# PSUM-resident index, packed-gate and iota operands for the Vector engine's one-hot builds in the PEER gate rounds

A Trainium2 kernel in raw Bass, reviewed for correctness before it was run.

## The reference

~~~python
import jax, jax.numpy as jnp
from jax import lax
import numpy as np
D_MODEL = 1024
BATCH = 1
SEQ = 256
DEPTH = 2
N_A_LAYERS = DEPTH // 2
N_B_LAYERS = DEPTH - N_A_LAYERS
CHUNK = 128
A_EXPAND = 2
A_WIDTH = A_EXPAND * D_MODEL
A_GROUPS = 16
A_GROUP_DIM = A_WIDTH // A_GROUPS
HEAD_DIM = 64
N_Q_HEADS = D_MODEL // HEAD_DIM
N_KV_HEADS = max(1, N_Q_HEADS // 8)
Q_PER_KV = N_Q_HEADS // N_KV_HEADS
B_WIDTH = N_Q_HEADS * HEAD_DIM
KV_WIDTH = N_KV_HEADS * HEAD_DIM
WINDOW = 128
ROPE_THETA = 10000.0
EPS = 1e-5
def rms_norm(x, g):
    xf = x.astype(jnp.float32)
    y = xf * lax.rsqrt(jnp.mean(xf * xf, axis=-1, keepdims=True) + EPS) * g.astype(jnp.float32)
    return y.astype(x.dtype)
def layer_norm(x, g, b):
    xf = x.astype(jnp.float32)
    mu = jnp.mean(xf, axis=-1, keepdims=True)
    xc = xf - mu
    var = jnp.mean(xc * xc, axis=-1, keepdims=True)
    y = xc * lax.rsqrt(var + EPS) * g.astype(jnp.float32) + b.astype(jnp.float32)
    return y.astype(x.dtype)
def rotary(x, pos):
    dh = x.shape[-1]
    inv_freq = ROPE_THETA ** (-jnp.arange(0, dh, 2, dtype=jnp.float32) / dh)
    ang = pos[:, None] * inv_freq[None, :]
    cos = jnp.cos(ang)[None, :, None, :].astype(x.dtype)
    sin = jnp.sin(ang)[None, :, None, :].astype(x.dtype)
    x1, x2 = jnp.split(x, 2, axis=-1)
    return jnp.concatenate([x1 * cos - x2 * sin, x2 * cos + x1 * sin], axis=-1)
def band(t):
    b, s, h, d = t.shape
    blk = t.reshape(b, s // CHUNK, CHUNK, h, d)
    prev = jnp.concatenate([jnp.zeros_like(blk[:, :1]), blk[:, :-1]], axis=1)
    return jnp.concatenate([prev, blk], axis=2)
def gmlp_mixer(h, w_in, ln_g, ln_b, ws, bs, w_out):
    b, s, _ = h.shape
    nc = s // CHUNK
    z = h @ w_in
    u, v, g = jnp.split(z, 3, axis=-1)
    v = layer_norm(v, ln_g, ln_b)
    v = v.reshape(b, nc, CHUNK, A_GROUPS, A_GROUP_DIM)
    causal = jnp.tril(jnp.ones((CHUNK, CHUNK), dtype=bool))
    wsm = jnp.where(causal[None], ws, jnp.zeros_like(ws)).astype(v.dtype)
    sv = jnp.einsum('gts,bcsgd->bctgd', wsm, v) + bs.T[:, :, None].astype(v.dtype)
    sv = sv.reshape(b, s, A_WIDTH)
    y = u * sv * jax.nn.silu(g)
    return y @ w_out
def swa_mixer(h, k_band, v_band, pos, w_in, b_q, sinks, w_out):
    b, s, _ = h.shape
    nb = s // CHUNK
    z = h @ w_in
    q, g = jnp.split(z, 2, axis=-1)
    q = (q + b_q).reshape(b, s, N_Q_HEADS, HEAD_DIM)
    q = rotary(q, pos).reshape(b, nb, CHUNK, N_KV_HEADS, Q_PER_KV, HEAD_DIM)
    scores = jnp.einsum('bnqhrd,bnkhd->bnhrqk', q, k_band).astype(jnp.float32) * (HEAD_DIM ** -0.5)
    qi = jnp.arange(CHUNK)[:, None]
    kj = jnp.arange(2 * CHUNK)[None, :]
    rel = kj - CHUNK - qi
    in_window = (rel <= 0) & (rel > -WINDOW)
    key_valid = (jnp.arange(nb)[:, None] * CHUNK + jnp.arange(2 * CHUNK)[None, :] - CHUNK) >= 0
    mask = in_window[None] & key_valid[:, None, :]
    scores = jnp.where(mask[None, :, None, None], scores, -jnp.inf)
    sink = sinks.astype(jnp.float32).reshape(N_KV_HEADS, Q_PER_KV)[None, None, :, :, None, None]
    m = jnp.maximum(jnp.max(scores, axis=-1, keepdims=True), sink)
    p = jnp.exp(scores - m)
    denom = jnp.sum(p, axis=-1, keepdims=True) + jnp.exp(sink - m)
    p = (p / denom).astype(v_band.dtype)
    o = jnp.einsum('bnhrqk,bnkhd->bnqhrd', p, v_band).reshape(b, s, B_WIDTH)
    y = o * jax.nn.silu(g)
    return y @ w_out
def first_inputs(seed: int = 0) -> dict:
    key = jax.random.key(seed)
    ks = jax.random.split(key, 20)
    f32 = jnp.float32
    nrm = lambda k, shp, sc: jax.random.normal(k, shp, f32) * sc
    return {
        "x": nrm(ks[0], (BATCH, SEQ, D_MODEL), 1.0),
        "a_norm_g": 1.0 + nrm(ks[1], (N_A_LAYERS, D_MODEL), 0.02),
        "a_w_in": nrm(ks[2], (N_A_LAYERS, D_MODEL, 3 * A_WIDTH), D_MODEL ** -0.5),
        "a_ln_g": 1.0 + nrm(ks[3], (N_A_LAYERS, A_WIDTH), 0.02),
        "a_ln_b": nrm(ks[4], (N_A_LAYERS, A_WIDTH), 0.02),
        "a_ws": nrm(ks[5], (N_A_LAYERS, A_GROUPS, CHUNK, CHUNK), 0.5 * CHUNK ** -0.5),
        "a_bs": 1.0 + nrm(ks[6], (N_A_LAYERS, A_GROUPS, CHUNK), 0.02),
        "a_w_out": nrm(ks[7], (N_A_LAYERS, A_WIDTH, D_MODEL), 0.5 * A_WIDTH ** -0.5),
        "kv_norm_g": 1.0 + nrm(ks[8], (D_MODEL,), 0.02),
        "w_kv": nrm(ks[9], (D_MODEL, 2 * KV_WIDTH), D_MODEL ** -0.5),
        "b_kv": nrm(ks[10], (2 * KV_WIDTH,), 0.02),
        "b_norm_g": 1.0 + nrm(ks[11], (N_B_LAYERS, D_MODEL), 0.02),
        "b_w_in": nrm(ks[12], (N_B_LAYERS, D_MODEL, 2 * B_WIDTH), D_MODEL ** -0.5),
        "b_bq": nrm(ks[13], (N_B_LAYERS, B_WIDTH), 0.02),
        "b_sinks": nrm(ks[14], (N_B_LAYERS, N_Q_HEADS), 1.0),
        "b_w_out": nrm(ks[15], (N_B_LAYERS, B_WIDTH, D_MODEL), B_WIDTH ** -0.5),
        "final_norm_g": 1.0 + nrm(ks[16], (D_MODEL,), 0.02),
    }
def first_block(x, a_norm_g, a_w_in, a_ln_g, a_ln_b, a_ws, a_bs, a_w_out, kv_norm_g, w_kv, b_kv,
              b_norm_g, b_w_in, b_bq, b_sinks, b_w_out, final_norm_g):
    b, s, _ = x.shape
    pos = jnp.arange(s, dtype=jnp.float32)
    h = x
    k_band = None
    v_band = None
    for l in range(DEPTH):
        if l < N_A_LAYERS:
            i = l
            h = h + gmlp_mixer(rms_norm(h, a_norm_g[i]), a_w_in[i], a_ln_g[i], a_ln_b[i],
                               a_ws[i], a_bs[i], a_w_out[i])
        else:
            if l == N_A_LAYERS:
                kv = rms_norm(h, kv_norm_g) @ w_kv + b_kv
                k, v = jnp.split(kv, 2, axis=-1)
                k = rotary(k.reshape(b, s, N_KV_HEADS, HEAD_DIM), pos)
                v = v.reshape(b, s, N_KV_HEADS, HEAD_DIM)
                k_band = band(k)
                v_band = band(v)
            i = l - N_A_LAYERS
            h = h + swa_mixer(rms_norm(h, b_norm_g[i]), k_band, v_band, pos,
                              b_w_in[i], b_bq[i], b_sinks[i], b_w_out[i])
    return rms_norm(h, final_norm_g)
DEPTH_2 = 1
N_HEADS_NA = 8
N_HEADS_DIL = 8
D_NA = N_HEADS_NA * HEAD_DIM
D_DIL = N_HEADS_DIL * HEAD_DIM
D_MIX = D_NA + D_DIL
GRID_W = 64
NA_ROWS_MAX = 8
NA_COLS = 16
DIL_CONFIGS = ((128, 1), (512, 4), (2048, 16))
Q_BLOCK = 128
PEER_HEADS = 8
PEER_NKEYS = 128
PEER_N = PEER_NKEYS * PEER_NKEYS
PEER_DKEY = 256
PEER_TOPK = 16
PEER_TOKEN_BLOCK = 128
EPS_2 = 1e-6
def rmsnorm(x, g):
    xf = x.astype(jnp.float32)
    y = xf * lax.rsqrt(jnp.mean(xf * xf, axis=-1, keepdims=True) + EPS_2)
    return (y * g.astype(jnp.float32)).astype(x.dtype)
def alibi_slopes(n):
    return (2.0 ** (-8.0 * (np.arange(n) + 1) / n)).astype(np.float32)
def na_index(seq):
    rows = seq // GRID_W
    wr = min(NA_ROWS_MAX, rows)
    t = np.arange(seq)
    r, c = t // GRID_W, t % GRID_W
    r0 = np.clip(r - wr // 2, 0, rows - wr)
    c0 = np.clip(c - NA_COLS // 2, 0, GRID_W - NA_COLS)
    kr = r0[:, None, None] + np.arange(wr)[None, :, None]
    kc = c0[:, None, None] + np.arange(NA_COLS)[None, None, :]
    shape = (seq, wr, NA_COLS)
    idx = np.broadcast_to(kr * GRID_W + kc, shape).reshape(seq, -1)
    dr = np.broadcast_to(kr - r[:, None, None] + NA_ROWS_MAX - 1, shape).reshape(seq, -1)
    dc = np.broadcast_to(kc - c[:, None, None] + NA_COLS - 1, shape).reshape(seq, -1)
    return idx.astype(np.int32), dr.astype(np.int32), dc.astype(np.int32)
def dilated_index(seq, window, dilation):
    half = window // (2 * dilation)
    off = dilation * np.arange(-half, half + 1)
    pos = np.arange(seq)[:, None] + off[None, :]
    valid = (pos >= 0) & (pos < seq)
    idx = np.clip(pos, 0, seq - 1).astype(np.int32)
    return idx, valid, np.abs(off).astype(np.float32)
def gathered_attention(q, k, v, idx, bias, valid):
    B, H, S, hd = q.shape
    nblk = S // Q_BLOCK
    K = idx.shape[-1]
    scale = hd ** -0.5
    q_blocks = jnp.moveaxis(q.reshape(B, H, nblk, Q_BLOCK, hd), 2, 0)
    idx_blocks = idx.reshape(nblk, Q_BLOCK, K)
    bias_blocks = jnp.moveaxis(bias.reshape(H, nblk, Q_BLOCK, K), 1, 0)
    valid_blocks = valid.reshape(nblk, Q_BLOCK, K)
    def block(args):
        qb, ib, bb, mb = args
        kg = jnp.take(k, ib, axis=2)
        vg = jnp.take(v, ib, axis=2)
        s = jnp.einsum('bhqd,bhqkd->bhqk', qb, kg, preferred_element_type=jnp.float32) * scale + bb
        s = jnp.where(mb, s, -jnp.inf)
        lse = jax.nn.logsumexp(s, axis=-1)
        p = jnp.exp(s - lse[..., None])
        o = jnp.einsum('bhqk,bhqkd->bhqd', p.astype(v.dtype), vg)
        return o, lse
    o, lse = lax.map(block, (q_blocks, idx_blocks, bias_blocks, valid_blocks))
    o = jnp.moveaxis(o, 0, 2).reshape(B, H, S, hd)
    lse = jnp.moveaxis(lse, 0, 2).reshape(B, H, S)
    return o, lse
def peer(h, wq, subkeys, u_tab, v_tab):
    B, S, D = h.shape
    T = B * S
    hf = h.reshape(T, D)
    q = (hf @ wq).reshape(T, PEER_HEADS, 2, PEER_DKEY // 2)
    sc = jnp.einsum('thpd,pnd->thpn', q, subkeys, preferred_element_type=jnp.float32)
    top_v, top_i = lax.top_k(sc, PEER_TOPK)
    cand_v = (top_v[:, :, 0, :, None] + top_v[:, :, 1, None, :]).reshape(T, PEER_HEADS, -1)
    cand_id = (top_i[:, :, 0, :, None] * PEER_NKEYS + top_i[:, :, 1, None, :]).reshape(T, PEER_HEADS, -1)
    best_v, best_j = lax.top_k(cand_v, PEER_TOPK)
    ids = jnp.take_along_axis(cand_id, best_j, axis=-1)
    gates = jax.nn.softmax(best_v, axis=-1)
    E = PEER_HEADS * PEER_TOPK
    nblk = T // PEER_TOKEN_BLOCK
    x_blocks = hf.reshape(nblk, PEER_TOKEN_BLOCK, D)
    id_blocks = ids.reshape(nblk, PEER_TOKEN_BLOCK, E)
    g_blocks = gates.reshape(nblk, PEER_TOKEN_BLOCK, E)
    def block(args):
        xb, ib, gb = args
        ub = jnp.take(u_tab, ib, axis=0)
        a = jnp.einsum('td,ted->te', xb, ub, preferred_element_type=jnp.float32)
        w = gb * jax.nn.gelu(a, approximate=False)
        vb = jnp.take(v_tab, ib, axis=0)
        return jnp.einsum('te,ted->td', w.astype(vb.dtype), vb)
    y = lax.map(block, (x_blocks, id_blocks, g_blocks))
    return y.reshape(B, S, D)
def second_inputs(seed: int = 0) -> dict:
    key = jax.random.key(seed)
    ks = jax.random.split(key, 16)
    f32 = jnp.float32
    L, D = DEPTH_2, D_MODEL
    def nrm(k, shape, std):
        return jax.random.normal(k, shape, f32) * std
    return {
        "x": nrm(ks[0], (BATCH, SEQ, D), 1.0),
        "c": nrm(ks[1], (BATCH, D), 1.0),
        "ada_w": nrm(ks[2], (L, D, 6 * D), 0.5 * D ** -0.5),
        "ada_b": nrm(ks[3], (L, 6 * D), 0.01),
        "norm1_g": 1.0 + nrm(ks[4], (L, D), 0.02),
        "w_in": nrm(ks[5], (L, D, 3 * D_MIX), D ** -0.5),
        "na_rpb": nrm(ks[6], (L, N_HEADS_NA, 2 * NA_ROWS_MAX - 1, 2 * NA_COLS - 1), 0.1),
        "out_norm_na_g": 1.0 + nrm(ks[7], (L, D_NA), 0.02),
        "out_norm_dil_g": 1.0 + nrm(ks[8], (L, D_DIL), 0.02),
        "w_out": nrm(ks[9], (L, D_MIX, D), D_MIX ** -0.5),
        "norm2_g": 1.0 + nrm(ks[10], (L, D), 0.02),
        "peer_wq": nrm(ks[11], (L, D, PEER_HEADS * PEER_DKEY), D ** -0.5),
        "peer_subkeys": nrm(ks[12], (L, 2, PEER_NKEYS, PEER_DKEY // 2), (PEER_DKEY // 2) ** -0.5),
        "peer_u": nrm(ks[13], (L, PEER_N, D), D ** -0.5),
        "peer_v": nrm(ks[14], (L, PEER_N, D), 1.0),
        "final_g": 1.0 + nrm(ks[15], (D,), 0.02),
    }
def second_block(x, c, ada_w, ada_b, norm1_g, w_in, na_rpb, out_norm_na_g, out_norm_dil_g,
              w_out, norm2_g, peer_wq, peer_subkeys, peer_u, peer_v, final_g):
    B, S, D = x.shape
    na_idx_np, na_dr, na_dc = na_index(S)
    na_idx = jnp.asarray(na_idx_np)
    na_valid = jnp.ones(na_idx_np.shape, dtype=bool)
    slopes = alibi_slopes(N_HEADS_DIL)
    dil_tables = []
    for (window, dilation) in DIL_CONFIGS:
        idx_np, valid_np, dist = dilated_index(S, window, dilation)
        bias = np.broadcast_to((-slopes[:, None] * dist[None, :])[:, None, :],
                               (N_HEADS_DIL, S, idx_np.shape[1]))
        dil_tables.append((jnp.asarray(idx_np), jnp.asarray(np.ascontiguousarray(bias)), jnp.asarray(valid_np)))
    def heads(t, n):
        return t.reshape(B, S, n, HEAD_DIM).transpose(0, 2, 1, 3)
    def merge(t):
        return t.transpose(0, 2, 1, 3).reshape(B, S, -1)
    for l in range(DEPTH_2):
        mod = jax.nn.silu(c) @ ada_w[l] + ada_b[l]
        sh1, sc1, g1, sh2, sc2, g2 = jnp.split(mod[:, None, :], 6, axis=-1)
        h = rmsnorm(x, norm1_g[l]) * (1.0 + sc1) + sh1
        proj = h @ w_in[l]
        qa, ka, va, qd, kd, vd = jnp.split(
            proj, [D_NA, 2 * D_NA, 3 * D_NA, 3 * D_NA + D_DIL, 3 * D_NA + 2 * D_DIL], axis=-1)
        na_bias = na_rpb[l][:, na_dr, na_dc].astype(jnp.float32)
        o_na, _ = gathered_attention(heads(qa, N_HEADS_NA), heads(ka, N_HEADS_NA),
                                     heads(va, N_HEADS_NA), na_idx, na_bias, na_valid)
        qdh, kdh, vdh = heads(qd, N_HEADS_DIL), heads(kd, N_HEADS_DIL), heads(vd, N_HEADS_DIL)
        outs, lses = [], []
        for (idx_d, bias_d, valid_d) in dil_tables:
            o_i, lse_i = gathered_attention(qdh, kdh, vdh, idx_d, bias_d, valid_d)
            outs.append(o_i.astype(jnp.float32))
            lses.append(lse_i)
        alpha = jax.nn.softmax(jnp.stack(lses, 0), axis=0)
        o_dil = jnp.einsum('nbhs,nbhsd->bhsd', alpha, jnp.stack(outs, 0)).astype(x.dtype)
        y = jnp.concatenate([rmsnorm(merge(o_na), out_norm_na_g[l]),
                             rmsnorm(merge(o_dil), out_norm_dil_g[l])], axis=-1) @ w_out[l]
        x = x + g1 * y
        h2 = rmsnorm(x, norm2_g[l]) * (1.0 + sc2) + sh2
        x = x + g2 * peer(h2, peer_wq[l], peer_subkeys[l], peer_u[l], peer_v[l])
    return rmsnorm(x, final_g)
def setup_inputs(seed=0):
    out = dict(first_inputs(seed))
    for name, value in second_inputs(seed + 1).items():
        if name != "x":
            out[name + "_2"] = value
    return out
def reference(
    x, a_norm_g, a_w_in, a_ln_g, a_ln_b, a_ws, a_bs, a_w_out, kv_norm_g, w_kv, b_kv, b_norm_g,
    b_w_in, b_bq, b_sinks, b_w_out, final_norm_g, c_2, ada_w_2, ada_b_2, norm1_g_2, w_in_2,
    na_rpb_2, out_norm_na_g_2, out_norm_dil_g_2, w_out_2, norm2_g_2, peer_wq_2, peer_subkeys_2,
    peer_u_2, peer_v_2, final_g_2,
):
    x = first_block(
        x, a_norm_g, a_w_in, a_ln_g, a_ln_b, a_ws, a_bs, a_w_out, kv_norm_g, w_kv, b_kv,
        b_norm_g, b_w_in, b_bq, b_sinks, b_w_out, final_norm_g,
    )
    return second_block(
        x, c_2, ada_w_2, ada_b_2, norm1_g_2, w_in_2, na_rpb_2, out_norm_na_g_2,
        out_norm_dil_g_2, w_out_2, norm2_g_2, peer_wq_2, peer_subkeys_2, peer_u_2, peer_v_2,
        final_g_2,
    )
_drawn_inputs = setup_inputs
def setup_inputs(seed=0):
    import zlib
    import numpy as np
    out = dict(_drawn_inputs(seed))
    spreads = {}
    factors = {'a_norm_g': 2.884,
     'a_ln_g': 7.664,
     'a_ln_b': 7.675,
     'a_bs': 3.901,
     'kv_norm_g': 5.844,
     'b_kv': 2.689,
     'b_norm_g': 5.599,
     'b_bq': 6.683,
     'b_sinks': 2.951,
     'norm1_g_2': 3.843,
     'na_rpb_2': 2.723,
     'out_norm_na_g_2': 60.495,
     'out_norm_dil_g_2': 57.524,
     'final_g_2': 22.632,
     'norm2_g_2': 15.012}
    for name, (base, spread) in spreads.items():
        noise = np.random.default_rng([zlib.crc32(name.encode()), seed]).standard_normal(out[name].shape)
        drawn = base * np.exp(spread * noise) if base else spread * noise
        out[name] = __import__('jax').numpy.asarray(drawn.astype(out[name].dtype))
    for name, factor in factors.items():
        out[name] = (out[name] * factor).astype(out[name].dtype)
    return out
~~~

## The kernel before

This version passed the check below.

Parts that the change does not touch are left out, as marked.

~~~python
from contextlib import ExitStack
import numpy as np
import concourse.bass as bass
from concourse import mybir
F32 = mybir.dt.float32
F32R = mybir.dt.float32r
F16 = mybir.dt.float16
U32 = mybir.dt.uint32
I32 = mybir.dt.int32
ALU = mybir.AluOpType
ACT = mybir.ActivationFunctionType
AX_X = mybir.AxisListType.X
P = 128
T = 256
NT = T // P
D = 1024
KC = D // P
CW = KC * P
AW = 2048
AG = AW // P
HD = 64
NPAIR = 8
NMOD = 6 * D // P
NK = 128
PH = 8
TOPK = 16
NEG = -1e30
EPS_A = 1e-5
EPS_B = 1e-6
RING = 4
C_V, C_UG = 0, AG
C_AOUT = C_UG + 2 * AG
C_KV = C_AOUT + 2 * KC
C_QG = C_KV + 2
C_BOUT = C_QG + 2 * NPAIR
C_V2 = C_BOUT + KC
C_QK = C_V2 + KC
C_COUT = C_QK + 2 * NPAIR
C_WQ = C_COUT + KC
TOP = 24
EARLY = TOP + T // 8
C_U = C_WQ + 2 * PH
C_V1 = C_U + EARLY
C_UV = C_V1 + EARLY
LATE = NK - EARLY
NCHUNK = C_UV + 2 * LATE
assert C_WQ % RING == 2 and EARLY % RING == 0 and C_UV % RING == 2
V_AG, V_KG, V_BG, V_BQ, V_BK, V_N1, V_N2 = 0, 8, 16, 24, 32, 33, 41
V_ADAB, V_OG = 49, 49 + NMOD
V_FG = V_OG + 8
NVEC = V_FG + 8
V_BV = NVEC
ROWS = [TOPK // (a + 1) for a in range(TOPK)]
STARTS = [sum(ROWS[:a]) for a in range(TOPK)]
NCAND = sum(ROWS)
GATE_SCALE = 2.0 ** 15
def qg_chunk(m):
    return C_QG + 2 * m - (m < 2)
def qk_chunk(m):
    return C_QK + 2 * m - (m < 2)
def v2_chunk(n):
    return C_V2 + n if n < 7 else C_QK + 3
VB_CHUNK = C_QG + 3
class Chain:
    def __init__(self, eng, sem):
        self.eng, self.sem, self.n = eng, sem, 0
    def mark(self, ins):
        self.n += 1
        ins.then_inc(self.sem, 1)
        return self.n
    def after(self, n):
        self.eng.wait_ge(self.sem, n)
    def __call__(self, ins):
        self.after(self.mark(ins))
def up(c, g=None, per=1):
    return c if g is None else g * per + c
def tiles(view, c, g=None, per=1, width=1):
    if g is None:
        return view[:, c:c + width]
    n = view.shape[1] // per * per
    grouped = view[:, 0:n].rearrange("p (g j) n -> p g j n", j=per)
    return grouped[:, bass.ds(g + c // per, 1), c % per:c % per + width].rearrange("p a j n -> p (a j) n")
def column(view, c, g=None, per=1):
    if g is None:
        return view[:, c:c + 1]
    n = view.shape[1] // per * per
    return view[:, 0:n].rearrange("p (g j) -> p g j", j=per)[:, bass.ds(g + c // per, 1), c % per]
def two_block_kernel(nc, stream, xT, vecs, cI, cB, rows, wsT, adaT, att_bias, skT, spill, out):
    with ExitStack() as ctx:
        def sb(name, shape, dt=F32):
            return ctx.enter_context(nc.sbuf_tensor(name, shape, dt))
        def sem(name):
            return ctx.enter_context(nc.semaphore(name))
        raw = sb("raw", [P, RING, CW])
        WH = sb("WH", [P, RING, CW], F32R)
        WL = sb("WL", [P, RING, CW], F32R)
        X1 = sb("X1", [P, 2, KC, T], F32R)
        X1H, X1L = X1[:, 0], X1[:, 1]
        idio = sb("idio", [P, 2 * P])
        ident, iota = idio[:, 0:P], idio[:, P:2 * P]
        ones = sb("ones", [P, P])
        vec = sb("vec", [P, NVEC + 1])
        small = sb("small", [P, 168])
        tmp = [sb(f"tmp{i}", [P, T]) for i in range(6)]
        base_wv = nc.sbuf_base
        wvH = sb("wvH", [P, 2, T], F32R)
        wvL = sb("wvL", [P, 2, T], F32R)
        hot_more = sb("hot_more", [P, 6 * NK])
        base = nc.sbuf_base
        A = sb("A", [P, NK, T])
        assert nc.lookup_mloc(A).addr == base and nc.lookup_mloc(wvH).addr == base_wv
        base_hot = nc.lookup_mloc(tmp[3]).addr
        firstH, firstL = (nc.alloc_sbuf_tensor_at(name, [P, 2, P], F32R, offset=nc.lookup_mloc(t).addr)
                          for name, t in (("firstH", tmp[0]), ("firstL", tmp[1])))
        O1 = nc.alloc_sbuf_tensor_at("O1", [P, 8, NK], F32, offset=base_hot)
        O2a = nc.alloc_sbuf_tensor_at("O2a", [P, 4, NK], F16, offset=base_hot + 8 * NK * 4)
        gate_w = nc.alloc_sbuf_tensor_at("gate_w", [P, T], F32, offset=base_hot + 10 * NK * 4)
        O2b = nc.alloc_sbuf_tensor_at("O2b", [P, 2, 4, NK], F16, offset=base_hot + 12 * NK * 4)
        i1_w = nc.alloc_sbuf_tensor_at("i1_w", [P, T], F32, offset=base_hot + 16 * NK * 4)
        gate_h = gate_w[:, :].bitcast(F16).rearrange("p (t x) -> p t x", x=2)
        assert base_hot + 20 * NK * 4 <= base
        lastH, lastL = (nc.alloc_sbuf_tensor_at(name, [P, T], F32R, offset=nc.lookup_mloc(hot_more).addr + i * T * 4)
                        for i, name in enumerate(("lastH", "lastL")))
        def at(name, kib, shape, dt=F32):
            off = int(kib * 1024)
            assert off + int(np.prod(shape[1:])) * 4 <= T * NK * 4, name
            return nc.alloc_sbuf_tensor_at(name, shape, dt, offset=base + off)
        x = at("x", 0, [P, KC, T])
        uR = at("uR", 8, [P, 2, T])
        X2H = at("X2H", 8, [P, KC, T], F32R)
        X2L = at("X2L", 16, [P, KC, T], F32R)
        XGH = at("XGH", 8, [P, KC, T + 2], F32R)
        XGL = at("XGL", 16.25, [P, KC, T + 2], F32R)
        vF = at("vF", 32, [P, KC, T + 2])
        YH = at("YH", 24, [P, AG, T], F32R)
        YL = at("YL", 40, [P, AG, T], F32R)
        ada = at("ada", 56, [P, 2, D])
        cb = at("cb", 64, [P, D])
        V = at("V", 68, [P, NT, AW])
        sq0 = at("sq0", 24, [P, KC, T])
        xg0 = at("xg0", 32, [P, KC, T])
        lng = at("lng", 84, [P, AG, P])
        lnb = at("lnb", 92, [P, AG, P])
        ws = at("ws", 100, [P, AG, P])
        bsb = at("bsb", 108, [P, AG, P])
        cBt = at("cBt", 116, [P, 8 * P])
        perm, cosT, sinT = cBt[:, 0:P], cBt[:, P:3 * P], cBt[:, 3 * P:5 * P]
        mask = cBt[:, 5 * P:8 * P]
        R = at("R", 120.5, [P, 2, T])
        nm = at("nm", 122.5, [P, T])
        nt = at("nt", 123.5, [P, T])
        vst = at("vst", 124.5, [P, NT, 8, 6])
        sinkb = at("sinkb", 125, [P, NPAIR, 4])
        minus_sink = at("minus_sink", 125.25, [P, NPAIR, 4])
        vs = at("vs", 125.75, [P, 2, T])
        sgate = at("sgate", 68, [P, NPAIR, T])
        oT = at("oT", 68, [P, NPAIR, T])
        s = at("s", 76, [P, 4, T])
        pr = at("pr", 80, [P, 4, T])
        pT = at("pT", 84, [P, 2, 4, P])
        qs = at("qs", 88, [P, 2, T])
        qb = at("qb", 90, [P, 2, T])
        first_mean = qb[:, 1, :]
        ks = at("ks", 92, [P, 2, T])
        vB = at("vB", 94, [P, NT, P])
        on = at("on", 95, [P, NT, P])
        t3 = at("t3", 96, [P, 2, T])
        gr2 = at("gr2", 98, [P, 2, T])
        th = at("th", 100, [P, 2, T])
        s_h, pr_h = (a.rearrange("p (h t) k -> p h (t k)", h=2) for a in (s[:, :, :], pr[:, :, :]))
        F = at("F", 68, [P, KC, T])
        FY = at("FY", 76, [P, KC, T])
        bias = at("bias", 100, [P, 2, 4 * T])
        vC = at("vC", 108, [P, NT, D])
        below = at("below", TOP, [P, NT * PH, TOPK, NCAND], I32)
        qt = at("qt", 68, [P, 2, T])
        sc = at("sc", 70, [P, 2, NT, NK])
        v16 = at("v16", 72, [P, NT, 2 * PH, TOPK])
        i16 = at("i16", 74, [P, NT, 2 * PH, TOPK], U32)
        cand = at("cand", 76, [P, NT * PH, NCAND])
        cid = at("cid", 79.5, [P, NT * PH, NCAND])
        best = at("best", 83, [P, NT * PH, TOPK])
        pos = at("pos", 84, [P, NT * PH, TOPK], U32)
        i1 = at("i1", 87, [P, NT * PH, TOPK])
        i2 = at("i2", 88, [P, NT * PH, TOPK])
        sk = at("sk", 99, [P, 2, NK])
        sc2 = at("sc2", 90, [P, NT, NK])
        g2b = at("g2b", 92, [P, D])
        diags = at("diags", 100, [P, KC, P])
        zsum = at("zsum", 91.5, [P, NT * PH])
        xtok = at("xtok", 108, [P, NT, D])
        xt2 = at("xt2", 0, [P, NT, D])
        g2r = at("g2r", 8, [P, D])
        fgr = at("fgr", 12, [P, D])
        yo = at("yo", 16, [P, NT, D])
        unread = at("unread", 32, [P, NT, D])
        sqf = at("sqf", 24, [P, NT, D])
        modT, mod = small[:, 0:NMOD], small[:, NMOD:2 * NMOD]
        s1, s2 = small[:, 96:104], small[:, 104:112]
        rtok = small[:, 112:116]
        mx, negm, dsk = small[:, 116:120], small[:, 120:124], small[:, 124:128]
        small_es = small[:, 128:136].rearrange("p (a k) -> p a k", a=2)
        small_den = small[:, 136:144].rearrange("p (a k) -> p a k", a=2)
        small_rc = small[:, 144:152].rearrange("p (a k) -> p a k", a=2)
        mv = small[:, 152:156]
        rstd, st0, st1 = small[:, 156:158], small[:, 158:160], small[:, 160:162]
        st2, fsum = small[:, 162:163], small[:, 163:166]
        ps = ctx.enter_context(nc.psum_tensor("ps", [P, 8, 512], F32))
        gate_l, i1_l, i2_l = ps[:, 2, 0:T], ps[:, 2, T:2 * T], ps[:, 3, 0:T]
        v_second = ps[:, 4, 0:T].rearrange("p (r k) -> p r k", k=TOPK)
        i_second = ps[:, 4, T:2 * T].rearrange("p (r k) -> p r k", k=TOPK)
        place_key = ps[:, 5, 0:T].rearrange("p (r k) -> p r k", k=TOPK)
        first_u = ps[:, 6, 0:T].bitcast(U32).rearrange("p (r k) -> p r k", k=TOPK)
        second_u = ps[:, 6, T:2 * T].bitcast(U32).rearrange("p (r k) -> p r k", k=TOPK)
        raw_in = [sem(f"raw_in{i}") for i in range(RING)]
        h_done, l_done, chunk_done = sem("h_done"), sem("l_done"), sem("chunk_done")
        vec_in, c_in, a_in, b_in, sk_in = sem("vec_in"), sem("c_in"), sem("a_in"), sem("b_in"), sem("sk_in")
        x_in = [sem(f"x_in{i}") for i in range(2)]
        first_in = [sem(f"first_in{i}") for i in range(2)]
        half_high, half_low = sem("half_high"), sem("half_low")
        ada_in = [sem(f"ada_in{i}") for i in range(2)]
        bias_in = [sem(f"bias_in{i}") for i in range(2)]
        ada_used = sem("ada_used")
        dve_link, act_link = sem("dve_link"), sem("act_link")
        sum_ready, psn_ready, m_ready, root_ready, r_ready = (
            sem("sum_ready"), sem("psn_ready"), sem("m_ready"), sem("root_ready"), sem("r_ready"))
        rt_ready, rtok_ready, add_ready = sem("rt_ready"), sem("rtok_ready"), sem("add_ready")
        ones_ready, cb_ready = sem("ones_ready"), sem("cb_ready")
        pt_first, spread_out = sem("pt_first"), sem("spread_out")
        gate_high, gate_low, i1_copied = sem("gate_high"), sem("gate_low"), sem("i1_copied")
        sq_ready, sacc_done, x_ready, xr_ready = sem("sq_ready"), sem("sacc_done"), sem("x_ready"), sem("xr_ready")
        xg_ready, xh_ready, xl_ready = sem("xg_ready"), sem("xh_ready"), sem("xl_ready")
        yf_ready, yh_ready, yl_ready = sem("yf_ready"), sem("yh_ready"), sem("yl_ready")
        v_out, st_done = sem("v_out"), sem("st_done")
        ln_m, ln_root, xhat_ready = sem("ln_m"), sem("ln_root"), sem("xhat_ready")
        ws_ready, vs_ready, sv_mm = sem("ws_ready"), sem("vs_ready"), sem("sv_mm")
        ur_ready, th_ready = sem("ur_ready"), sem("th_ready")
        gr_ready, sg_ready, svb_ready = sem("gr_ready"), sem("sg_ready"), sem("svb_ready")
        k_ready, v_ready = sem("k_ready"), sem("v_ready")
        vt_ready, vt_mm, vf_ready, sink_ready = sem("vt_ready"), sem("vt_mm"), sem("vf_ready"), sem("sink_ready")
        shift_high, shift_low, near_ready = sem("shift_high"), sem("shift_low"), sem("near_ready")
        qb_ready, rope_mm, rope_s, rope_c, q_ready = (
            sem("qb_ready"), sem("rope_mm"), sem("rope_s"), sem("rope_c"), sem("q_ready"))
        s_mm, s_ready, mx_ready, negm_ready, dsk_ready = (
            sem("s_mm"), sem("s_ready"), sem("mx_ready"), sem("negm_ready"), sem("dsk_ready"))
        p_ready, es_ready, den_ready, rc_ready = sem("p_ready"), sem("es_ready"), sem("den_ready"), sem("rc_ready")
        pt_mm, pt_ready, o_mm, on_ready, ot_mm, ot_done = (
            sem("pt_mm"), sem("pt_ready"), sem("o_mm"), sem("on_ready"), sem("ot_mm"), sem("ot_done"))
        gate_ready = sem("gate_ready")
        qt_ready, sc_mm, sc_ready, sc_used = sem("qt_ready"), sem("sc_mm"), sem("sc_ready"), sem("sc_used")
        tr_mm, spill_done = sem("tr_mm"), sem("spill_done")
        lists_ready, lt_mm, lt_ready, exp_in, exp_ready = (
            sem("lists_ready"), sem("lt_mm"), sem("lt_ready"), sem("exp_in"), sem("exp_ready"))
        hot2_ready = [sem(f"hot2_ready{i}") for i in range(2)]
        gm_ready, prod_ready = sem("gm_ready"), sem("prod_ready")
        dist_ready, dist2_ready = sem("dist_ready"), sem("dist2_ready")
        hot_ready, gate_mm, gate_out = sem("hot_ready"), sem("gate_mm"), sem("gate_out")
        half_ready, pre_ready, gelu_ready, w_ready, wh_ready, wl_ready = (
            sem("half_ready"), sem("pre_ready"), sem("gelu_ready"), sem("w_ready"), sem("wh_ready"), sem("wl_ready"))
        z_ready, first_out = sem("z_ready"), sem("first_out")
        token_done, first_high, first_low = sem("token_done"), sem("first_high"), sem("first_low")
        fin_in, fy_ready, fsum_ready, out_ready, out_done = (
            sem("fin_in"), sem("fy_ready"), sem("fsum_ready"), sem("out_ready"), sem("out_done"))
        ada_sum, ln_r, t_ready, mxs_ready = sem("ada_sum"), sem("ln_r"), sem("t_ready"), sem("mxs_ready")
        vg_ready, mg_ready, acc_clear, diag_ready = (
            sem("vg_ready"), sem("mg_ready"), sem("acc_clear"), sem("diag_ready"))
        gained_out = ([t3[:, 0, :], t3[:, 1, :], gr2[:, 0, :], vB[:, :, :].rearrange("p t d -> p (t d)")]
                      + [FY[:, n, :] for n in range(4, KC)])
        block = ctx.enter_context(nc.Block())
        @block.sync
        def _(sp):
            def load(c, g=None, group=None, j=0):
                if g is not None or c >= RING:
                    sp.wait_ge(l_done, up(c - RING + 1, g, RING))
                slot = c % RING
                if g is None and C_COUT <= c < C_WQ:
                    sp.dma_start(raw[:, slot, :].rearrange("p (a n) -> p a n", a=2),
                                 half_tiles(c - C_COUT)).then_inc(raw_in[slot], 16)
                elif g is None:
                    sp.dma_start(raw[:, slot, :], stream[place(c)]).then_inc(raw_in[slot], 16)
                else:
                    sp.dma_start(raw[:, slot:slot + 1, :], group[j][:, bass.ds(g, 1), :]).then_inc(raw_in[slot], 16)
            def half_tiles(i):
                pair, half = i % 4, slice(i // 4 * 512, i // 4 * 512 + 512)
                return stream[C_COUT + 2 * pair:C_COUT + 2 * pair + 2].rearrange("a p n -> p a n")[:, :, half]
            def place(c):
                if NCHUNK - 6 <= c < NCHUNK - 2:
                    return NCHUNK - (5, 3, 6, 4)[c - (NCHUNK - 6)]
                for first, last in ((C_AOUT + 1, C_AOUT + 2), (C_KV + 1, VB_CHUNK), (C_QK - 1, C_QK + 3)):
                    if first <= c <= last:
                        return first if c == last else c + 1
                return c
            def groups(c, n):
                return stream[c:c + RING * n].rearrange("(g j) p n -> j p g n", j=RING)
            def row(lo, n):
                return rows[lo:lo + n].partition_broadcast(P)
            for c in range(2):
                sp.dma_start(raw[:, c, 0:CW // 2], stream[c, :, 0:CW // 2]).then_inc(first_in[c], 16)
            for c in range(2):
                sp.dma_start(raw[:, c, CW // 2:CW], stream[c, :, CW // 2:CW]).then_inc(raw_in[c], 16)
            load(2)
            load(3)
            sp.dma_start(idio[:, :], cI).then_inc(c_in, 16)
            sp.dma_start(cb[:, :], row(0, D)).then_inc(c_in, 16)
            sp.dma_start(ada[:, 0, :], adaT[0]).then_inc(ada_in[0], 16)
            later = ([(ws[:, :, :], wsT, a_in)], [(lng[:, :, :].rearrange("p g n -> p (g n)"), row(D, AW), a_in)],
                     [(lnb[:, :, :].rearrange("p g n -> p (g n)"), row(D + AW, AW), a_in)],
                     [(bsb[:, :, :].rearrange("p g n -> p (g n)"), row(D + 2 * AW, AW), a_in)],
                     [(cBt[:, 0:6 * P], cB[:, 0:6 * P], b_in), (cBt[:, 6 * P:8 * P], cB[:, 7 * P:9 * P], b_in),
                      (vec[:, V_BV:V_BV + 1], rows[D + 3 * AW:D + 3 * AW + P].rearrange("(p a) -> p a", a=1), b_in),
                      (sinkb[:, :, :].rearrange("p m k -> p (m k)"), row(D + 3 * AW + P, 32), b_in)])
            for k, loads in enumerate(later):
                for j in range(RING):
                    load(RING * (k + 1) + j)
                    if j == 1:
                        for dst, src, done in loads:
                            sp.dma_start(dst, src).then_inc(done, 16)
            first = len(later) + 1
# ... lines 319 to 344 left out
        def fours(eng, n, step):
            for j in range(4):
                step(j)
            with eng.Fori(1, n // 4) as g:
                for j in range(4):
                    step(j, g)
        iota4 = iota.unsqueeze(1).broadcast_to([P, 4, NK])
        def of_four(row, e, half):
            return row[:, 8 * e + 4 * half:8 * e + 4 * half + 4].unsqueeze(2).broadcast_to([P, 4, NK])
# ... lines 354 to 368 left out
        ROUNDS = T // 8
        @block.scalar
        def _(act):
# ... lines 372 to 731 left out
            act.wait_ge(lt_mm, 1)
            act.activation(gate_h[:, :, 1], gate_l, ACT.Copy, scale=GATE_SCALE).then_inc(gate_high, 1)
            act.activation(tmp[2][:, :], i2_l, ACT.Copy).then_inc(lt_ready, 1)
            early_step(TOP - 2)
# ... lines 736 to 836 left out
        def _(dve):
# ... lines 838 to 1263 left out
            lo(C_COUT + 5)
            lo(C_COUT + 6)
            cout_out(0)
            cout_out(1)
            lo(C_COUT + 7)
            dve.tensor_tensor(diags[:, :, :], ident.unsqueeze(1).broadcast_to([P, KC, P]),
                              mod[:, 40:48].unsqueeze(2).broadcast_to([P, KC, P]), ALU.mult).then_inc(diag_ready, 1)
            cout_out(2)
            cout_out(3)
            lo(C_WQ)
            cout_out(4)
            cout_out(5)
            lo(C_WQ + 1)
            cout_out(6)
            cout_out(7)
            dve.wait_ge(psn_ready, 10)
            dve.tensor_scalar(st0, ps[:, 7, 0:NT], 1.0 / D, EPS_B, ALU.mult, ALU.add).then_inc(m_ready, 1)
            token_root(7)
            dve.wait_ge(psn_ready, 11)
            def between_tiles(kc):
                if kc == 3:
                    lo(C_WQ + 2)
            modulated(1, s2, mod[:, 24:32], ps[:, 7, T:2 * T], between_tiles)
            def top16(rows, firsts, bests, places, taken):
                a = [link.mark(dve.max(b[:, 0:8], row)) for row, b in zip(rows, bests)]
                for row, b, place, first in zip(rows, bests, places, a):
                    link.after(first)
                    link.mark(dve.max_index(place[:, 0:8], b[:, 0:8], row))
                c = [taken.mark(dve.match_replace(rest, b[:, 0:8], row, NEG)) for row, rest, b in zip(rows, firsts, bests)]
                d = []
                for rest, b, replaced in zip(firsts, bests, c):
                    taken.after(replaced)
                    d.append(link.mark(dve.max(b[:, 8:16], rest)))
                for rest, b, place, second in zip(firsts, bests, places, d):
                    link.after(second)
                    last = link.mark(dve.max_index(place[:, 8:16], b[:, 8:16], rest))
                return last
            used = Chain(dve, sc_used)
            for n in range(2 * PH):
                dve.wait_ge(sc_ready, n + 1)
                last = top16([sc[:, n % 2, t, :] for t in range(NT)], [sc2[:, t, :] for t in range(NT)],
                             [v16[:, t, n, :] for t in range(NT)], [i16[:, t, n, :] for t in range(NT)], used)
            link.after(last)
            vr = v16[:, :, :, :].rearrange("p t (h q) k -> p (t h) q k", q=2)
            ir = i16[:, :, :, :].rearrange("p t (h q) k -> p (t h) q k", q=2)
            R16 = NT * PH
            link.mark(dve.tensor_copy(v_second, vr[:, :, 1, :]))
            link(dve.tensor_copy(i_second, ir[:, :, 1, :]))
            steps_ = [(a, a + 1, ROWS[a], STARTS[a]) for a in range(8)] + [(8, TOPK, 1, STARTS[8])]
            for a, b, n, at0 in steps_:
                w = n * (b - a)
                va, ia = vr[:, :, 0, a:b], ir[:, :, 0, a:b]
                vb, ib = v_second[:, :, 0:n], i_second[:, :, 0:n]
                if n > 1:
                    va, ia = va.broadcast_to([P, R16, n]), ia.broadcast_to([P, R16, n])
                elif b - a > 1:
                    vb, ib = vb.broadcast_to([P, R16, b - a]), ib.broadcast_to([P, R16, b - a])
                link.mark(dve.tensor_tensor(cand[:, :, at0:at0 + w], va, vb, ALU.add))
                link.mark(dve.scalar_tensor_tensor(out=cid[:, :, at0:at0 + w], in0=ia, scalar=float(NK), in1=ib,
                                                   op0=ALU.mult, op1=ALU.add))
            link.after(link.n)
            for r in range(1, R16, 2):
                rs = (r - 1, r)
                last = top16([cand[:, k, :] for k in rs], [sc2[:, k % 2, 0:NCAND] for k in rs],
                             [best[:, k, :] for k in rs], [pos[:, k, :] for k in rs], link)
            link.after(last)
            link(dve.tensor_copy(zsum[:, :], best[:, :, 0]))
            dve.tensor_tensor(best[:, :, :], best[:, :, :], zsum[:, :].unsqueeze(2).broadcast_to([P, R16, TOPK]),
                              ALU.subtract).then_inc(exp_in, 1)
            link.mark(dve.tensor_scalar(place_key, pos[:, :, :], float(NK * NK), None, ALU.mult))
            link(dve.scalar_tensor_tensor(out=cid[:, :, :], in0=iota[:, 0:NCAND].unsqueeze(1).broadcast_to([P, R16, NCAND]),
                                          scalar=float(NK * NK), in1=cid[:, :, :], op0=ALU.mult, op1=ALU.add))
            link(dve.tensor_tensor(below[:, :, :, :], cid[:, :, :].unsqueeze(2).broadcast_to([P, R16, TOPK, NCAND]),
                                   place_key.unsqueeze(3).broadcast_to([P, R16, TOPK, NCAND]), ALU.subtract))
            link(dve.tensor_reduce(pos[:, :, :], below[:, :, :, :].bitcast(U32), AX_X, ALU.min))
            link.mark(dve.tensor_scalar(first_u, pos[:, :, :], 7, None, ALU.logical_shift_right))
            link(dve.tensor_scalar(second_u, pos[:, :, :], NK - 1, None, ALU.bitwise_and))
            link.mark(dve.tensor_copy(i1[:, :, :], first_u))
            link(dve.tensor_copy(i2[:, :, :], second_u))
            dve.wait_ge(exp_ready, 1)
            link(dve.tensor_reduce(zsum[:, :], best[:, :, :], AX_X, ALU.add))
            link(dve.reciprocal(zsum[:, :], zsum[:, :]))
            dve.tensor_tensor(best[:, :, :], best[:, :, :], zsum[:, :].unsqueeze(2).broadcast_to([P, R16, TOPK]),
                              ALU.mult).then_inc(lists_ready, 1)
            dve.wait_ge(lt_mm, 1)
            dve.wait_ge(gate_high, 1)
            dve.scalar_tensor_tensor(out=gate_h[:, :, 0], in0=gate_l, scalar=GATE_SCALE, in1=gate_h[:, :, 1],
                                     op0=ALU.mult, op1=ALU.subtract).then_inc(gate_low, 1)
            dve.tensor_copy(i1_w[:, :], i1_l).then_inc(i1_copied, 1)
            dve.wait_ge(gate_low, 1)
            dve.wait_ge(i1_copied, 1)
            dve.wait_ge(lt_ready, 1)
            def gated_round(e):
                dve.wait_ge(gate_out, e + 1)
                dve.wait_ge(gelu_ready, in_place(e))
                gates = ps[:, gate_bank(e):gate_bank(e) + 2, :].rearrange("p b (t n) -> p (b t) n", t=4)
                done = A[:, 0:in_place(e), 8 * e:8 * e + 8].rearrange("p j t -> p t j")
                dve.scalar_tensor_tensor(out=done, in0=gates[:, :, 0:in_place(e)], scalar=1.0 / GATE_SCALE, in1=done,
                                         op0=ALU.mult, op1=ALU.mult).then_inc(gm_ready, 1)
            def product_round(m):
                j, n = TOP + m, 8 * (m + 1)
                dve.wait_ge(gelu_ready, j + 1)
                dve.wait_ge(gate_out, m + 1)
                dve.tensor_tensor(A[:, j, 0:n], A[:, j, 0:n], ps[:, j % 2, 0:n], ALU.mult).then_inc(prod_ready, 1)
            def hot_first(e, half):
                if e >= 1:
                    dve.wait_ge(gate_mm, 2 * e - 1 + half)
                for n in range(4 * half, 4 * half + 4):
                    t = 8 * e + n
                    hot = dve.tensor_scalar(O1[:, n, :], iota, i1_w[:, t:t + 1], gate_w[:, t:t + 1],
                                            ALU.is_equal, ALU.mult)
                hot.then_inc(hot_ready, 1)
            for e in range(ROUNDS):
                hot_first(e, 0)
                dve.tensor_tensor(O2a[:, :, :], iota4, of_four(i2_l, e, 0), ALU.is_equal).then_inc(hot2_ready[0], 1)
                hot_first(e, 1)
                if e >= 2:
                    product_round(e - 2)
                if e >= 1:
                    gated_round(e - 1)
                if e == 24:
                    dve.wait_ge(first_high, 1)
                    dve.tensor_tensor(firstL[:, :, :], A[:, 0:2, 0:P], firstH[:, :, :].bitcast(F32),
                                      ALU.subtract).then_inc(first_low, 1)
            gated_round(ROUNDS - 1)
            product_round(ROUNDS - 2)
            product_round(ROUNDS - 1)
            dve.wait_ge(gm_ready, ROUNDS)
            dve.wait_ge(prod_ready, ROUNDS)
            dve.wait_ge(l_done, C_V1 + 3)
            def early_down(j, g=None):
                dve.wait_ge(wh_ready, up(j + 1, g, 4))
                if g is not None or j >= 2:
                    dve.wait_ge(chunk_done, up(C_V1 + j - 1, g, 4))
                dve.tensor_tensor(wvL[:, j % 2:j % 2 + 1, :], tiles(A, j, g, 4),
                                  wvH[:, j % 2:j % 2 + 1, :].bitcast(F32), ALU.subtract).then_inc(wl_ready, 1)
                if g is not None or j >= 1:
                    lo(C_V1 + 2 + j, g)
            fours(dve, EARLY, early_down)
            lo(C_UV + 2)
            def up_sum(i, g=None):
                dve.wait_ge(half_ready, up(i + 1, g, 2))
                dve.tensor_tensor(tmp[i % 2][:, :], ps[:, i % 2, 0:T], tmp[i % 2][:, :],
                                  ALU.add).then_inc(pre_ready, 1)
            def gated(i, g=None):
                up_sum(i, g)
                dve.wait_ge(gelu_ready, up(EARLY + i + 1, g, 2))
                if g is not None or i >= 2:
                    dve.wait_ge(wl_ready, up(EARLY + i - 1, g, 2))
                dve.tensor_tensor(tmp[2 + i % 2][:, :].unsqueeze(1), tmp[i % 2][:, :].unsqueeze(1),
                                  tiles(A, EARLY + i, g, 2), ALU.mult).then_inc(w_ready, 1)
            def w_low(i, g=None):
                dve.wait_ge(wh_ready, up(EARLY + i + 1 - (i == LATE - 1) + (i == LATE - 2), g, 2))
                if i == LATE - 1:
                    dve.tensor_tensor(lastL[:, :], tmp[2 + i % 2][:, :], lastH[:, :].bitcast(F32),
                                      ALU.subtract).then_inc(wl_ready, 1)
                    return
                dve.wait_ge(chunk_done, down_done(i - 2) if g is None else up(C_UV + 2 * i - 1, g, 4))
                dve.tensor_tensor(wvL[:, i % 2, :], tmp[2 + i % 2][:, :], wvH[:, i % 2, :].bitcast(F32),
                                  ALU.subtract).then_inc(wl_ready, 1)
            lo(C_UV + 3)
            gated(0)
            w_low(0)
            lo(C_UV + 4)
            lo(C_UV + 5)
            def column_step(i, g=None):
                gated(i, g)
                w_low(i, g)
                lo(C_UV + 4 + 2 * i, g)
                lo(C_UV + 5 + 2 * i, g)
            column_step(1)
            column_step(2)
            with dve.Fori(1, (LATE - 4) // 2) as g:
                column_step(1, g)
                column_step(2, g)
            gated(LATE - 3)
            w_low(LATE - 3)
            lo(NCHUNK - 2)
            gated(LATE - 2)
            gated(LATE - 1)
            lo(NCHUNK - 1)
            w_low(LATE - 1)
            w_low(LATE - 2)
            dve.wait_ge(fin_in, 48)
            def gained(t, h):
                cols = slice(h * 512, h * 512 + 512)
                return dve.tensor_tensor(yo[:, t, cols], ps[:, 4 + 2 * t + h, :], g2r[:, cols], ALU.mult)
            def last_half(h):
                cols = slice(h * 512, h * 512 + 512)
                dve.wait_ge(token_done, h + 2)
                link(dve.tensor_tensor(ps[:, 6 + h, :], ps[:, 6 + h, :], g2r[:, cols], ALU.mult))
                dve.tensor_tensor(yo[:, 1, cols], ps[:, 6 + h, :], xt2[:, 1, cols], ALU.add).then_inc(fy_ready, 1)
            def last_root(t):
                dve.wait_ge(ln_root, t + 2)
                m, y, p = (ps[:, 2 + t, k:k + 1] for k in range(3))
                link(dve.reciprocal(y, st1[:, t:t + 1]))
                link(dve.tensor_scalar(p, y, y, m, ALU.mult, ALU.mult))
                link(dve.tensor_scalar(p, p, -0.5, 1.5, ALU.mult, ALU.add))
# ... lines 1462 to 1615 left out
        def _(pe):
# ... lines 1617 to 2086 left out
            pe.wait_ge(lists_ready, 1)
            for row, src in ((gate_l, best), (i1_l, i1), (i2_l, i2)):
                for t in range(NT):
                    mm = pe.transpose(row[:, t * P:(t + 1) * P],
# ... lines 2091 to 2094 left out
            for e in range(ROUNDS):
# ... lines 2096 to 2098 left out
                for n in range(8):
# ... lines 2100 to 2103 left out
                    for part in (1, 0):
                        mm = pe.matmul(ps[:, gate_bank(e) + half, k * P:(k + 1) * P], O1[:, n, :].bitcast(F16).rearrange("p (i x) -> p i x", x=2)[:, :, part],
                                       (O2a, O2b[:, e % 2])[half][:, k, :], start=(part == 1), stop=(part == 0))
                    if k == 3:
# ... lines 2108 to 2185 left out
def _constants():
    ident = np.eye(P, dtype=np.float32)
    iota = np.tile(np.arange(P, dtype=np.float32), (P, 1))
# ... lines 2189 to 2208 left out
    dil = (-slopes[:, None, None] * d[None] + logc[None]).astype(np.float32)
    return np.concatenate([ident, iota], 1), np.concatenate([perm, cosT, sinT, mask], 1), dil
def _window_index():
    grid, wr, wc = 64, 4, 16
# ... lines 2213 to 2220 left out
def kernel(**inputs):
# ... lines 2222 to 2269 left out
    aps = [nc.dram_tensor(k, x.shape, F32, kind="ExternalInput").ap() for k, x in arrays.items()]
    spill = nc.dram_tensor("spill", [P, 3 * D], F32, kind="Internal").ap()
    out = nc.dram_tensor("out", [T, D], F32, kind="ExternalOutput").ap()
# ... lines 2273 to 2276 left out
~~~

## The change

In each gate round the Vector engine builds eight gate-weighted one-hot matrices by comparing an iota row with each token's first-key index and multiplying by its packed gate. This version feeds those `tensor_scalar` instructions from PSUM. The transposed indices are read in place from `i1_l`, the packed fp16 pair is copied back over `gate_l`, and the iota row is copied into a free part of bank 3. The SBUF copy `i1_w` and its semaphore go away, and the instruction no longer reads SBUF, which keeps it out of the two-port mode that locks GpSimd out.

~~~diff
--- before.py
+++ after.py
@@ -115,9 +115,8 @@
         O1 = nc.alloc_sbuf_tensor_at("O1", [P, 8, NK], F32, offset=base_hot)
         O2a = nc.alloc_sbuf_tensor_at("O2a", [P, 4, NK], F16, offset=base_hot + 8 * NK * 4)
         gate_w = nc.alloc_sbuf_tensor_at("gate_w", [P, T], F32, offset=base_hot + 10 * NK * 4)
         O2b = nc.alloc_sbuf_tensor_at("O2b", [P, 2, 4, NK], F16, offset=base_hot + 12 * NK * 4)
-        i1_w = nc.alloc_sbuf_tensor_at("i1_w", [P, T], F32, offset=base_hot + 16 * NK * 4)
         gate_h = gate_w[:, :].bitcast(F16).rearrange("p (t x) -> p t x", x=2)
         assert base_hot + 20 * NK * 4 <= base
         lastH, lastL = (nc.alloc_sbuf_tensor_at(name, [P, T], F32R, offset=nc.lookup_mloc(hot_more).addr + i * T * 4)
                         for i, name in enumerate(("lastH", "lastL")))
@@ -206,8 +205,9 @@
         rstd, st0, st1 = small[:, 156:158], small[:, 158:160], small[:, 160:162]
         st2, fsum = small[:, 162:163], small[:, 163:166]
         ps = ctx.enter_context(nc.psum_tensor("ps", [P, 8, 512], F32))
         gate_l, i1_l, i2_l = ps[:, 2, 0:T], ps[:, 2, T:2 * T], ps[:, 3, 0:T]
+        iota_p = ps[:, 3, T:T + NK]
         v_second = ps[:, 4, 0:T].rearrange("p (r k) -> p r k", k=TOPK)
         i_second = ps[:, 4, T:2 * T].rearrange("p (r k) -> p r k", k=TOPK)
         place_key = ps[:, 5, 0:T].rearrange("p (r k) -> p r k", k=TOPK)
         first_u = ps[:, 6, 0:T].bitcast(U32).rearrange("p (r k) -> p r k", k=TOPK)
@@ -226,9 +226,9 @@
             sem("sum_ready"), sem("psn_ready"), sem("m_ready"), sem("root_ready"), sem("r_ready"))
         rt_ready, rtok_ready, add_ready = sem("rt_ready"), sem("rtok_ready"), sem("add_ready")
         ones_ready, cb_ready = sem("ones_ready"), sem("cb_ready")
         pt_first, spread_out = sem("pt_first"), sem("spread_out")
-        gate_high, gate_low, i1_copied = sem("gate_high"), sem("gate_low"), sem("i1_copied")
+        gate_high, gate_low, gate_packed = sem("gate_high"), sem("gate_low"), sem("gate_packed")
         sq_ready, sacc_done, x_ready, xr_ready = sem("sq_ready"), sem("sacc_done"), sem("x_ready"), sem("xr_ready")
         xg_ready, xh_ready, xl_ready = sem("xg_ready"), sem("xh_ready"), sem("xl_ready")
         yf_ready, yh_ready, yl_ready = sem("yf_ready"), sem("yh_ready"), sem("yl_ready")
         v_out, st_done = sem("v_out"), sem("st_done")
@@ -1348,11 +1348,12 @@
             dve.wait_ge(lt_mm, 1)
             dve.wait_ge(gate_high, 1)
             dve.scalar_tensor_tensor(out=gate_h[:, :, 0], in0=gate_l, scalar=GATE_SCALE, in1=gate_h[:, :, 1],
                                      op0=ALU.mult, op1=ALU.subtract).then_inc(gate_low, 1)
-            dve.tensor_copy(i1_w[:, :], i1_l).then_inc(i1_copied, 1)
             dve.wait_ge(gate_low, 1)
-            dve.wait_ge(i1_copied, 1)
+            dve.tensor_copy(gate_l, gate_w[:, :]).then_inc(gate_packed, 1)
+            dve.tensor_copy(iota_p, iota).then_inc(gate_packed, 1)
+            dve.wait_ge(gate_packed, 2)
             dve.wait_ge(lt_ready, 1)
             def gated_round(e):
                 dve.wait_ge(gate_out, e + 1)
                 dve.wait_ge(gelu_ready, in_place(e))
@@ -1369,9 +1370,9 @@
                 if e >= 1:
                     dve.wait_ge(gate_mm, 2 * e - 1 + half)
                 for n in range(4 * half, 4 * half + 4):
                     t = 8 * e + n
-                    hot = dve.tensor_scalar(O1[:, n, :], iota, i1_w[:, t:t + 1], gate_w[:, t:t + 1],
+                    hot = dve.tensor_scalar(O1[:, n, :], iota_p, i1_l[:, t:t + 1], gate_l[:, t:t + 1],
                                             ALU.is_equal, ALU.mult)
                 hot.then_inc(hot_ready, 1)
             for e in range(ROUNDS):
                 hot_first(e, 0)
~~~

## The check

The check is the build for the chip, then a run in the instruction-level simulator with its race detector on. The run must end, and the outputs must be finite and agree with the reference within bounds. The ways it can end:

A. it passes
B. a data race: two accesses to the same memory (SBUF, PSUM or DRAM) that nothing orders, a PSUM bank conflict among them
C. a semaphore race: a wait that different increments can meet, or an increment or clear that is not ordered with a wait and can change what the wait sees
D. deadlock or hang: instructions wait on each other for ever, whether the build finds the cycle, the simulator stops, or the run times out
E. NaN or inf turns up in an output or on the way
F. wrong values: finite, but they differ from the reference by more than the check allows
G. a read of memory that was never written or still holds another tile's data, or an access out of bounds
H. the build refuses the kernel: no space, an operand or instruction that the hardware rules do not allow, or a check of the builder such as low-precision accumulation
I. the chip stops the program with an error

## The review, before the run

**Bank 3, the new iota copy (least trust).** `iota_p = ps[:, 3, T:T + NK]` takes columns 256–383 of bank 3. `i2_l` takes columns 0–255 of the same bank, on all 128 partitions.

After `lt_mm`, ScalarE issues two activations. The first reads `gate_l` and increments `gate_high`. The second is `act.activation(tmp[2][:, :], i2_l, ACT.Copy).then_inc(lt_ready, 1)`, which reads bank 3.

VectorE waits on `lt_mm`, `gate_high` and its own `gate_low`, then issues `dve.tensor_copy(iota_p, iota)`. Its `dve.wait_ge(lt_ready, 1)` comes only after that copy. `gate_high` covers the first activation only, so nothing orders the ScalarE read of bank 3 against the VectorE write to bank 3.

The bytes are disjoint, but the Trainium skill's PSUM page says two engines collide per bank and quadrant, even at disjoint columns.

The old code kept this discipline. Before `lt_ready` it touched only bank 2, and it read `i2_l` only afterwards. `gated_round` likewise waits on `gate_out`, although the rows it multiplies need only the matmul result. Both waits order a read against a read of one bank.

In time the two accesses probably miss each other. The second activation ends roughly 0.2–0.4 µs after `gate_high`. The iota copy follows a 256-column `scalar_tensor_tensor` and a 256-column copy, about 0.6–0.7 µs. A check that needs real overlap would pass it; one that asks for a semaphore order by bank would not. Moving the `lt_ready` wait above the copy would close the gap.

**Bank 2, `gate_l` overwritten.** PE wrote it (`lt_mm`), ScalarE has read it (`gate_high`) and VectorE has read it (`gate_low`). All three are waited on before `dve.tensor_copy(gate_l, gate_w[:, :])`. Safe.

**Banks 2 and 3 through the rounds.** They now stay live for all 32 rounds. `i2_l` was already read from bank 3 every round, so the two-bank gate group cannot be banks 2–3. `product_round` uses `ps[:, j % 2]`, banks 0 and 1. `last_root` uses banks 2 and 3 after the rounds. No visible access conflicts, though some PE and ScalarE code is not shown.

**Semaphores.** `gate_packed` gets two increments, both from VectorE, once each, and is waited on at 2. Neither increment alone meets it. `i1_copied` has no visible remaining user. The later `hot_ready`, `gate_mm` and `gate_out` counts are unchanged.

**Read after write on VectorE.** The wait for 2 covers both copies before `hot_first` reads them. `gate_w` is complete before it is copied, because both fp16 halves are waited on.

**Operand rules.** The new `tensor_scalar` has one tensor input and two `[P, 1]` scalars in PSUM, all fp32. Pointer scalars do not count against the one-PSUM-tensor limit. `last_root` already issues `dve.tensor_scalar(p, y, y, m, ...)` with all of them in PSUM. Both copies write 4-byte elements. Shapes match: 256 by 256, and 128 by 128.

**Numerics.** The high half is at most 32768, fp16 bits 0x7800, so the packed word is a finite fp32 and a copy keeps its bits. It was already passed through a multiply by 1.0. The indices and iota are small integers, so the equality is exact.

**Memory.** Removing `i1_w` only leaves a hole at `base_hot + 16 * NK * 4`; no other allocation moves. `iota_p` is written before any read, and VectorE writes do not change PSUM written-bits.

Chances: A 0.37, B 0.54, C 0.01, D 0.01, E 0.01, F 0.02, G 0.01, H 0.03, I 0.00.
Forecast: B.

## The result

The version failed with a data race.

~~~text
PsumBankConflict: PSUM bank conflict (core 0): DVE WRITE(ps) and the earlier Activation READ(ps) both use PSUM bank 3, partitions 0-31, and nothing orders them: the earlier instruction is Activation instruction #600 and engine DVE is only synchronized with Activation instructions through #599. Two engines may not access one 2048-byte PSUM bank within the same 32-partition quadrant at the same time, reads included and whether or not their bytes overlap (here partitions 0-127 on Activation and 0-127 on DVE): the bank is one single-ported RAM per partition and the hardware does not arbitrate. On trn2 the NEFF runs to completion and NRT reports TRAINIUM_NC_ERROR_TYPE_PSUM_COLLISION (NRT_EXEC_COMPLETED_WITH_ERR, code 1004), a colliding read can return corrupted data and a colliding Activation or DVE write is mostly dropped; measured for every pairing of a PE write, an Activation read or write and a DVE read or write in one block, clean across quadrants and across banks. Order the two with a semaphore wait, or put them on different banks. (neuron-cc's scheduler fences such pairs, in a pass concourse does not run; Tile serializes the accesses to each PSUM bank.)
Prior Instruction I-1809 : ACT Activation out=[dt.float32@tmp2_set:[[256, 128], [1, 256]]] in=[dt.float32@ps_set+1536:[[4096, 128], [1, 256]], 0, 1, 0] func=ActivationFunctionType.Copy  update:S[lt_ready]++1
Current Instruction I-4464 : DVE TensorCopy out=[dt.float32@ps_set+1792:[[4096, 128], [1, 128]]] in=[dt.float32@idio_set+128:[[256, 128], [1, 128]]]  update:S[gate_packed]++1
~~~

## The repair

A later version passed the same check. Against the failing version:

~~~diff
--- before.py
+++ after.py
@@ -1345,21 +1345,21 @@
             link(dve.reciprocal(zsum[:, :], zsum[:, :]))
             dve.tensor_tensor(best[:, :, :], best[:, :, :], zsum[:, :].unsqueeze(2).broadcast_to([P, R16, TOPK]),
                               ALU.mult).then_inc(lists_ready, 1)
             dve.wait_ge(lt_mm, 1)
             dve.wait_ge(gate_high, 1)
             dve.scalar_tensor_tensor(out=gate_h[:, :, 0], in0=gate_l, scalar=GATE_SCALE, in1=gate_h[:, :, 1],
                                      op0=ALU.mult, op1=ALU.subtract).then_inc(gate_low, 1)
             dve.wait_ge(gate_low, 1)
             dve.tensor_copy(gate_l, gate_w[:, :]).then_inc(gate_packed, 1)
+            dve.wait_ge(lt_ready, 1)
             dve.tensor_copy(iota_p, iota).then_inc(gate_packed, 1)
             dve.wait_ge(gate_packed, 2)
-            dve.wait_ge(lt_ready, 1)
             def gated_round(e):
                 dve.wait_ge(gate_out, e + 1)
                 dve.wait_ge(gelu_ready, in_place(e))
                 gates = ps[:, gate_bank(e):gate_bank(e) + 2, :].rearrange("p b (t n) -> p (b t) n", t=4)
                 done = A[:, 0:in_place(e), 8 * e:8 * e + 8].rearrange("p j t -> p t j")
                 dve.scalar_tensor_tensor(out=done, in0=gates[:, :, 0:in_place(e)], scalar=1.0 / GATE_SCALE, in1=done,
                                          op0=ALU.mult, op1=ALU.mult).then_inc(gm_ready, 1)
             def product_round(m):
                 j, n = TOP + m, 8 * (m + 1)
~~~

## Why

The fault is a missing order between ScalarE and VectorE on PSUM bank 3. ScalarE reads the bank in `act.activation(tmp[2][:, :], i2_l, ACT.Copy).then_inc(lt_ready, 1)`. VectorE writes it in the new `dve.tensor_copy(iota_p, iota).then_inc(gate_packed, 1)`.

Both operands are slices of `ps[:, 3, ...]`. `i2_l` is columns 0 to 255 and `iota_p` is columns 256 to 383. With 512 columns per bank, bank 3 starts at element 1536. The message shows exactly these addresses: `ps_set+1536` read by Activation and `ps_set+1792` written by DVE, each on 128 partitions. The bytes are disjoint, but the bank and the quadrants are the same.

The waits that VectorE passes after raising `lists_ready` and before the iota copy are `lt_mm`, `gate_high` and `gate_low`. `lt_mm` concerns PE. `gate_low` is VectorE's own increment. `gate_high` is raised by the first of two consecutive ScalarE activations, the one that reads `gate_l` in bank 2. The read of `i2_l` is the next activation, and it raises `lt_ready`.

In the failing version `dve.wait_ge(lt_ready, 1)` stands after the copy and after `dve.wait_ge(gate_packed, 2)`, so it comes too late. The message says the same in counts: the read is Activation instruction #600 and VectorE is synchronized only through #599. That #599 is the `gate_high` activation is a reading of the printed ScalarE order; the message does not name it.

In the version before, VectorE touched only PSUM bank 2 between the `lt_mm` wait and the `lt_ready` wait: it read `gate_l`, and it read `i1_l` for `i1_w`. Its first visible use of bank 3 after that came in the rounds, behind the wait. The change put a bank 3 access in front of the wait without moving the wait.

The repair moves one line. `dve.wait_ge(lt_ready, 1)` now stands between the copy into `gate_l` and the copy into `iota_p`. The chain becomes ScalarE read, `lt_ready`, VectorE write. This is a cure: the increment sits on the reading activation itself, so the wait passes only when that read is complete.

The copy into `gate_l` stays above the wait. It can, because it touches bank 2, and ScalarE's printed read of bank 2 is covered by `gate_high`. The first half of the diff is the added wait and the second half is the same line removed; nothing else changed. The move adds no cycle of waits in the printed code, since no wait of any kind stands between the two ScalarE activations.

The repaired version passed, so the other parts of the change, such as PSUM pointer scalars, the packed pair copied as fp32 and the removal of `i1_w`, are accepted by this check. The evidence does not settle whether the two accesses would overlap in time, since the check reports missing order and not measured overlap.

## On a chip

It can do harm on a chip if the two accesses overlap in time: the Trainium skill's PSUM page says that such a pair on one bank and quadrant raises `PSUM_COLLISION`, and that a colliding read can return wrong data. A bad read would spoil the copy of `i2_l` in `tmp[2]`. The message adds that a colliding VectorE write is mostly dropped, but the page says that a write colliding only with a read landed intact, so harm to `iota_p` from this pair is not established. Whether the two do overlap here is not shown by any run; only the missing order is certain.

## The review in hindsight

The review named the fault, the two instructions and the repair before the run. The deciding step was to ask which activation `gate_high` covers: "`gate_high` covers the first activation only, so nothing orders the ScalarE read of bank 3 against the VectorE write to bank 3." It then applied the rule by bank and quadrant and not by bytes.

Its weaker step was the timing argument, "In time the two accesses probably miss each other", which helped to leave 0.37 on a pass. An estimate of durations does not order two engines, and the message turned on "nothing orders them".

One supporting remark also went further than the printed code. The sentence that `gated_round` waits on `gate_out` "although the rows it multiplies need only the matmul result" rests on who raises `gate_out`, and that increment is not in the printed lines. The argument for the fault does not need it.

## What to carry to other kernels

When an operand moves into a free part of a PSUM bank, list every engine that touches any column of that bank, and find the semaphore that orders each pair. Disjoint columns do not separate two engines; look for another bank, another quadrant, or a wait on the completion of the other access itself.
When an engine issues two instructions with two semaphores, a wait on the first says nothing about the second. If a change adds an access ahead of an existing wait, check whether that wait was what protected the bank.
